# A change to a kernel

A Trainium2 kernel in raw Bass. Each change is traced through the code before it is run; then its result is given, and at the end why.

## The inputs

From the reference program:

~~~python
D_MODEL = 1024
BATCH = 1
SEQ = 512
DEPTH = 2
DEC_BATCH = 8
DEC_SEQ = 4
PAST_LEN = 2048
PAGE_SIZE = 128
N_EVEN = (DEPTH + 1) // 2
N_ODD = DEPTH // 2
CONV_K = 3
EPS = 1e-6
A_WIDTH = D_MODEL // 2
B_HEADS = 8
B_KV_HEADS = 2
B_GROUP = B_HEADS // B_KV_HEADS
B_HEAD_DIM = (D_MODEL // 2) // B_HEADS
WINDOW = 128
AB_SPLITS = [A_WIDTH, 2 * A_WIDTH, 3 * A_WIDTH, 3 * A_WIDTH + B_HEADS * B_HEAD_DIM,
             3 * A_WIDTH + (B_HEADS + B_KV_HEADS) * B_HEAD_DIM]
D_IN_AB = 3 * A_WIDTH + (B_HEADS + 2 * B_KV_HEADS) * B_HEAD_DIM
D_MIX_AB = A_WIDTH + B_HEADS * B_HEAD_DIM
C_HEADS = 8
C_DK = 128
C_DV = D_MODEL // C_HEADS
C_DK_T = C_HEADS * C_DK
C_DV_T = C_HEADS * C_DV
D_IN_C = 2 * C_DK_T + 2 * C_DV_T
HGRN_CHUNK = 64
D_FF = ((8 * D_MODEL // 3 + 255) // 256) * 256
kernel_name = 'hybrid_shortconv_swa_hgrn2_convffn_step'
_drawn_inputs = setup_inputs
def setup_inputs(seed: int = 0) -> dict:
    key = jax.random.key(seed)
    ks = jax.random.split(key, 24)
    f32 = jnp.float32
    def nrm(k, shape, scale=1.0):
        return scale * jax.random.normal(k, shape, f32)
    win_buf = min(WINDOW, PAST_LEN)
    return {
        'x_prompt': nrm(ks[0], (BATCH, SEQ, D_MODEL)),
        'x_sample': nrm(ks[1], (DEC_BATCH, DEC_SEQ, D_MODEL)),
        'state_conv_a': nrm(ks[2], (N_EVEN, DEC_BATCH, CONV_K - 1, A_WIDTH)),
        'cache_swa_k': nrm(ks[3], (N_EVEN, DEC_BATCH, win_buf, B_KV_HEADS, B_HEAD_DIM)),
        'cache_swa_v': nrm(ks[4], (N_EVEN, DEC_BATCH, win_buf, B_KV_HEADS, B_HEAD_DIM)),
        'state_hgrn': nrm(ks[5], (N_ODD, DEC_BATCH, C_HEADS, C_DK, C_DV), 0.3),
        'state_ffn_conv': nrm(ks[6], (DEPTH, DEC_BATCH, CONV_K - 1, D_FF), 0.5),
        'norm_mix_pre': 1.0 + nrm(ks[7], (DEPTH, D_MODEL), 0.02),
        'norm_mix_post': 1.0 + nrm(ks[8], (DEPTH, D_MODEL), 0.02),
        'norm_ffn_pre': 1.0 + nrm(ks[9], (DEPTH, D_MODEL), 0.02),
        'norm_ffn_post': 1.0 + nrm(ks[10], (DEPTH, D_MODEL), 0.02),
        'w_in_ab': nrm(ks[11], (N_EVEN, D_MODEL, D_IN_AB), D_MODEL ** -0.5),
        'conv_a_w': nrm(ks[12], (N_EVEN, CONV_K, A_WIDTH), CONV_K ** -0.5),
        'attn_sinks': nrm(ks[13], (N_EVEN, B_HEADS)),
        'w_out_ab': nrm(ks[14], (N_EVEN, D_MIX_AB, D_MODEL), D_MIX_AB ** -0.5),
        'w_in_c': nrm(ks[15], (N_ODD, D_MODEL, D_IN_C), D_MODEL ** -0.5),
        'hgrn_lb_logits': nrm(ks[16], (DEPTH, C_DK_T)),
        'hgrn_norm_g': 1.0 + nrm(ks[17], (N_ODD, C_DV), 0.02),
        'w_out_c': nrm(ks[18], (N_ODD, C_DV_T, D_MODEL), C_DV_T ** -0.5),
        'w_ffn_up': nrm(ks[19], (DEPTH, D_MODEL, 2 * D_FF), D_MODEL ** -0.5),
        'ffn_conv_w': nrm(ks[20], (DEPTH, CONV_K, D_FF), CONV_K ** -0.5),
        'w_ffn_down': nrm(ks[21], (DEPTH, D_FF, D_MODEL), D_FF ** -0.5),
    }
def setup_inputs(seed=0):
    import zlib
    import numpy as np
    out = dict(_drawn_inputs(seed))
    spreads = {}
    factors = {'norm_ffn_post': 2.914, 'hgrn_norm_g': 5.283}
    for name, (base, spread) in spreads.items():
        noise = np.random.default_rng([zlib.crc32(name.encode()), seed]).standard_normal(out[name].shape)
        drawn = base * np.exp(spread * noise) if base else spread * noise
        out[name] = __import__('jax').numpy.asarray(drawn.astype(out[name].dtype))
    for name, factor in factors.items():
        out[name] = (out[name] * factor).astype(out[name].dtype)
    return out
~~~

## The kernel

This version passes the check below. Parts that the changes do not touch are left out, as marked.

~~~python
from contextlib import ExitStack
import numpy as np
import concourse.bass as bass
from concourse import mybir
F32 = mybir.dt.float32
F32R = mybir.dt.float32r
I32 = mybir.dt.int32
ALU = mybir.AluOpType
ACT = mybir.ActivationFunctionType
AX_X = mybir.AxisListType.X
P = 128
D = 1024
TP, NB, TS = 512, 8, 4
T = TP + NB * TS
H = T // 2
KD = D // P
A_W = 512
CA = A_W // P
WIN = 128
NBLK = TP // WIN
HD = 64
GRP = 4
DFF = 2816
KF = DFF // P
KFH = KF // 2
HEADS = 8
CH = 128
NCH = TP // CH
SPANS = (64, 32, 16, 8)
EPS = 1e-6
F_FLOOR = 2e-9
NEG = -1e30
PHASES = [("in_ab", 18, 8), ("out_ab", 8, 8), ("up0", 2 * KF, 8), ("down0", 2 * KD, KFH),
          ("in_c", 4 * HEADS, 8), ("out_c", 8, 8), ("up1", 2 * KF, 8), ("down1", 2 * KD, KFH)]
UNIT0, TILE0, _n, _t = {}, {}, 0, 0
for _name, _units, _kt in PHASES:
    UNIT0[_name], TILE0[_name] = _n, _t
# ... lines 38 to 44 stand in the diff
V_LB = V_CONVF + 2 * 3 * KF
V_NG = V_LB + 16
V_SINK = V_NG + 1
# ... lines 48 to 50 left out
def gain_col(kind, layer):
    return V_GAIN + (kind * 2 + layer) * KD
def half_of(m):
    n, h = divmod(m, 2)
    kt = [k for name, u, k in PHASES if UNIT0[name] <= n < UNIT0[name] + u][0]
    first = (kt + 1) // 2
    return n, h, (0, first)[h], (first, kt - first)[h]
HALF = (KFH + 1) // 2 * P
class Steps:
    def __init__(self, sem):
        self.sem, self.n = sem, 0
    def mark(self, ins):
        ins.then_inc(self.sem, 1)
        self.n = self.n + 1
    def wait(self, eng):
        eng.wait_ge(self.sem, self.n)
def shape_tables():
# ... lines 68 to 71 left out
    bias = np.where(ok[:, None], -slopes[None, :, None] * dist[:, None], NEG).astype(np.float32)
# ... lines 73 to 91 left out
def build(nc, dram):
    ctx = ExitStack()
    def sb(name, shape, dt=F32, at=ctx):
        return at.enter_context(nc.sbuf_tensor(name, shape, dt))
    def bank(name):
        return ctx.enter_context(nc.psum_tensor(name, [P, 512], F32))
    def sem(name):
        return ctx.enter_context(nc.semaphore(name))
    with ctx:
        x = sb("x", [P, KD, T])
        rstd = sb("rstd", [P, T])
        S = [sb(f"scratch{i}", [P, T]) for i in range(4)]
        vec = sb("vec", [P, NV])
        lb = sb("lb", [P, 8, HEADS])
        eps = sb("eps", [P, 1])
        arrival = sb("arrival", [P, 6])
        ones = sb("ones", [P, P])
        ident = sb("ident", [P, P])
        sp = sb("sp", [P, NB, 2 + TS])
        st_f = sb("st_f", [P, 2, KF, NB, 2])
# ... lines 112 to 129 stand in the diff
                    v_sb = sb("v_sb", [P, T], F32, b)
                    kc = sb("kc", [P, NB, WIN + TS], F32, b)
                    vc = sb("vc", [P, NB, P], F32, b)
# ... lines 133 to 135 left out
                    bias = sb("bias", [P, 8, 2 * WIN], F32, b)
# ... lines 137 to 144 left out
                with ExitStack() as b:
# ... lines 146 to 149 left out
                    AT = sb("AT", [P, TP], F32, b)
# ... lines 151 to 160 left out
                    vbd = sb("vbd", [3 * NB * TS, NB, P], F32R, b)
                    own = sb("own", [3 * NB * TS, NB, P], F32, b)
                    masks = sb("masks", [P, 1 + len(SPANS), CH], I32, b)
# ... lines 164 to 173 stand in the diff
        half_done = sem("half_done")
        cols_done = sem("cols_done")
# ... lines 176 to 181 stand in the diff
        const_a = sem("const_a")
        const_c = sem("const_c")
        state0_in = sem("state0_in")
# ... lines 185 to 197 left out
        rescaled = sem("rescaled")
# ... lines 199 to 212 left out
        names = ("fl_ready", "sig_ready", "ff_ready", "lf_ready", "G_ready", "eG_ready", "qG_ready",
                 "kd_diff", "kd_exp", "kd_ready", "lev_diff", "lev_exp", "lev_ready", "diag_diff", "diag_exp",
                 "diag_ready", "al_done", "al_taken", "u_done", "us_done", "st_ready", "oc_done",
                 "osq_ready", "ostat_done", "ors_ready", "og_ready", "oy_ready", "oy_hi", "oy_lo",
                 "kdT_done", "kdT_hi", "kdT_copied", "v_hi", "v_lo", "vcT_done", "vcT_copied", "vbd_ready", "gn_ready",
                 "sg_ready", "gs_ready", "s0_scaled", "snew_ready", "lb_ready", "lb_done")
# ... lines 219 to 224 stand in the diff
            return ap.rearrange("p (b t) -> p b t", b=NB)
        def later(ap, span):
            return ap.rearrange("p (n a s) -> p n a s", a=2, s=span)[:, :, 1, :]
        R0, R1, R2 = [slice(i * NB * TS, (i + 1) * NB * TS) for i in range(3)]
        def halves_at(t, first):
            return {0: (), 1: (5, 6), 2: ()}.get(t, (t + 4,)) if first else (t + 4,)
        acc_v = [a[:, :, 0:H] for a in acc]
        block = ctx.enter_context(nc.Block())
        @block.sync
        def _(sp_q):
            def unit(name, u, i):
                n, kt_ = UNIT0[name] + u, half_of(2 * UNIT0[name])[3] + half_of(2 * UNIT0[name] + 1)[3]
                if not isinstance(i, int) or n + 4 * i >= 4:
                    sp_q.wait_ge(lo_ready, 2 * (n + 4 * i) - 6)
                src = dram["w_" + name]
# ... lines 240 to 267 left out
        def _(pe):
            def half(m, off, out, moving, kt_base, start, stop, tile_waits=None, ks=None, signal=1):
                n, half_, _, kts = half_of(m + off if isinstance(off, int) else m)
                slot = n % 2
                if ks is None or 0 in ks:
                    pe.wait_ge(lo_ready, m + 1 + off)
                for k in ks or range(kts):
                    cols = slice(half_ * HALF + k * P, half_ * HALF + (k + 1) * P)
                    kk_ = kt_base + k
                    if tile_waits is not None:
                        pe.wait_ge(*tile_waits(kk_))
                    passes = [(w_hi, moving[0]), (w_hi, moving[1]), (w_lo, moving[0])]
                    for q, (w, mv) in enumerate(passes):
                        for t in range(2):
                            mm = pe.matmul(acc[out][:, t, 0:H], w[slot][:, cols], mv[:, kk_, t * H:(t + 1) * H],
# ... lines 283 to 288 stand in the diff
            def last_half(m, moving, kt_base):
                n, half_, _, kts = half_of(m)
                pe.wait_ge(lo_ready, m + 1)
                for t in range(2):
                    for k in range(kts):
                        cols = slice(half_ * HALF + k * P, half_ * HALF + (k + 1) * P)
                        for q, (w, mv) in enumerate([(w_hi, moving[0]), (w_hi, moving[1]), (w_lo, moving[0])]):
                            mm = pe.matmul(acc[1][:, t, 0:H], w[n % 2][:, cols],
                                           mv[:, kt_base + k, t * H:(t + 1) * H],
                                           start=False, stop=k == kts - 1 and q == 2)
                    mm.then_inc((cols_done, half_done)[t], 1)
            def first_pair(name, norm):
                m = 2 * UNIT0[name]
                if TILE0[name]:
                    pe.wait_ge(evac, TILE0[name])
# ... lines 304 to 311 stand in the diff
                    for t in range(2):
                        if src is S[1] and t == 0 and norm % 2:
# ... lines 314 to 320 stand in the diff
            def tile_ready(norm):
                return lambda k: (h_ready, KD * norm + k + 1)
            h = (h_hi, h_lo)
            def values_transposed(part):
                if part == 0:
                    pe.wait_ge(evac, tile("in_ab", 5))
                    for n in range(NBLK):
                        mm = pe.transpose(A[2][:, n * P:(n + 1) * P], v_sb[:, n * P:(n + 1) * P], ident[:])
                else:
                    b0 = 4 * (part - 1)
                    if part == 2:
                        pe.wait_ge(vT_copied, 1)
                    for b in range(4):
                        c = TP + (b0 + b) * TS
                        mm = pe.transpose(A[4 - part][0:TS, b * P:(b + 1) * P], v_sb[:, c:c + TS], ident[:])
                mm.then_inc(vT_done, 1)
            def sample_scores():
# ... lines 338 to 340 left out
                for b in range(NB):
                    r = 32 * (b % 4)
                    mm = pe.matmul(A[b // 4][r:r + 32, 0:WIN + TS], qbd[:, b, :], kc[:, b, :], start=True, stop=True)
                mm.then_inc(s_done, 1)
            def sample_probs_transposed():
                pe.wait_ge(p_ready, 1)
                pe.wait_ge(vT_copied, 3)
                for c in range(2):
                    pe.transpose(A[2][:, c * P:(c + 1) * P], pr_s[:, c, 0:WIN], ident[:])
                    mm = pe.transpose(A[3][0:TS, c * P:(c + 1) * P], pr_s[:, c, WIN:WIN + TS], ident[:])
# ... lines 351 to 359 left out
            def scores(s):
# ... lines 361 to 364 left out
                for j in range(GRP):
                    mm = pe.matmul(A[j // 2][:, (j % 2) * 256 + lo_k:(j % 2) * 256 + 256],
# ... lines 367 to 369 left out
            def probs_transposed(s):
# ... lines 371 to 374 left out
                for c in range(1 if s < 2 else 0, 2):
                    for j in range(GRP):
                        mm = pe.transpose(A[2 + c][:, j * P:(j + 1) * P], pr[s % 2][:, j, c * WIN:(c + 1) * WIN], ident[:])
                mm.then_inc(pT_done, 1)
            def attention_out(s):
                n, g = divmod(s, 2)
                pe.wait_ge(pT_copied, 2 * s + 4)
                first = 1 if n == 0 else 0
                for c in range(first, 2):
                    mm = pe.matmul(A[2][64 * g:64 * g + 64, :], vtok[:, n - 1 + c, 64 * g:64 * g + 64], pT[:, c, :],
                                   start=c == first, stop=c == 1)
                mm.then_inc(o_done, 1)
# ... lines 387 to 395 left out
            first_pair("in_ab", 0)
            pe.wait_ge(const_in, 48)
            for u in range(2, 18):
                pe.wait_ge(evac, u - 1)
                for e in range(2):
                    m = 2 * u + e
# ... lines 402 to 420 stand in the diff
                def up(i, units):
# ... lines 422 to 428 stand in the diff
                    up(i, range(4))
                name = f"down{layer}"
                def down(i, peeled_first):
                    for tile in range(2):
                        pe.wait_ge(evac, TILE0[name] + tile - 1 + 2 * i)
                        for r in range(2):
# ... lines 435 to 445 stand in the diff
                down(KD // 2 - 1, False)
                stats(norm + 1)
            ffn(0)
            def levels(hd, which):
                b = (1, 2, 3, 0, 1)[which]
                lhs, rhs = (E2, E1) if which == 0 else (lev[which - 1], lev[which - 1])
                for c in range(NCH):
                    cs = slice(c * CH, (c + 1) * CH)
                    out, moving = A[b][:, cs], rhs[:, cs]
                    if which:
                        out = A[b][:, c * (CH // 2):(c + 1) * (CH // 2)]
                        moving = later(moving, SPANS[which - 1])
                    mm = pe.matmul(out, lhs[:, cs], moving, start=True, stop=True)
                mm.then_inc(C["al_done"], 1)
            def hgrn_tick(t, prev, cur):
# ... lines 461 to 501 left out
                if cur is not None:
# ... lines 503 to 510 left out
                        pe.wait_ge(evac, tile("in_c", 2) + 4 * cur)
# ... lines 512 to 515 left out
                    if t == 7:
# ... lines 517 to 519 left out
                        for c in range(NCH):
                            mm = pe.matmul(A[2][:, c * P:(c + 1) * P], kt[:, c, :], vt[:, c, :], start=True, stop=True)
                        mm.then_inc(C["u_done"], 1)
            def head(hd, prev, units):
                for u in units:
                    pe.wait_ge(evac, TILE0["in_c"] + u - 1 + 4 * hd)
# ... lines 526 to 532 left out
            def yc_ready(k):
                return (C["oy_lo"], k + 1)
            m = 2 * UNIT0["out_c"]
            for u in range(2):
                pe.wait_ge(evac, TILE0["out_c"] + u - 1)
# ... lines 538 to 549 stand in the diff
            step = Steps(act_step)
            def split(m, off):
                s = m + off if isinstance(off, int) else m
                if s >= 2 * UNITS:
                    return
                n, h_, kt0, kts = half_of(s)
                if h_ == 0:
                    act.wait_ge(raw_ready[n % 4], 16 * ((m // 2) // 4 + 1) + (off * 2))
                if not isinstance(off, int) or s >= 4:
                    act.wait_ge(half_done, m - 3 + off)
                cols = slice(kt0 * P, (kt0 + kts) * P)
                act.copy(w_hi[n % 2][:, h_ * HALF:h_ * HALF + kts * P], raw[n % 4][:, cols]).then_inc(hi_ready, 1)
            def buffer_free(norm, k):
                if not isinstance(k, int) or (KD - 1) * norm + k >= 2:
                    act.wait_ge(sq_added, (KD - 1) * norm - 1 + k)
            def norm_root(norm, out):
# ... lines 566 to 574 stand in the diff
                    act.activation(h_hi[:, k, :], x[:, k, :], ACT.Copy, scale=vec[:, k + col:k + col + 1]
                                   ).then_inc(h_hi_ready, 1)
                    if name == "in_ab" and k < 2:
                        split(2 * k, 0)
                        split(2 * k + 1, 0)
                    if k == (7 if name == "in_ab" else 6):
                        split(2 * UNIT0[name] + 4, 0)
# ... lines 582 to 587 left out
            normed(0, gain_col(MIX_PRE, 0), "in_ab", lambda k: act.wait_ge(x_in[k], 16))
# ... lines 589 to 642 left out
            for m in range(1, 36):
# ... lines 644 to 651 left out
                    act.wait_ge(evac, tile("in_ab", 7 + 3 * c))
# ... lines 653 to 655 left out
                    act.wait_ge(evac, tile("in_ab", 8 + 3 * c))
# ... lines 657 to 659 left out
                if m == 13:
                    act.wait_ge(evac, tile("in_ab", 4))
# ... lines 662 to 671 left out
            def out_tile(count, norm, k, e):
                buffer_free(norm, k)
                act.wait_ge(evac, count)
                act.activation(S[e][:], mix[:, k, :], ACT.Square).then_inc(sq_ready, 1)
            def last_out(norm):
                k = KD - 1
                buffer_free(norm, k)
                act.wait_ge(mix_cols, (norm + 1) // 2)
                act.activation(S[1][:, 0:H], mix[:, k, 0:H], ACT.Square).then_inc(sq_cols, 1)
                act.wait_ge(evac, TILE0[("out_ab", "down0", "out_c", "down1")[norm // 2]] + KD)
                act.activation(S[1][:, H:T], mix[:, k, H:T], ACT.Square).then_inc(sq_ready, 1)
            def out_phase(name, norm):
                for k in range(KD):
# ... lines 685 to 690 stand in the diff
            def boundary(post, pre_kind=None, layer=None, name=None):
                norm_root(post, S[3])
                if post == 3:
# ... lines 694 to 699 left out
                normed(pre, gain_col(pre_kind, layer), name, lambda k: act.wait_ge(x_new, KD * (pre - 1) + 1 + k))
            out_phase("out_ab", 1)
            boundary(1, FFN_PRE, 0, "up0")
            act.wait_ge(stored, 5 * 16)
            def ffn(layer):
                name = f"up{layer}"
                def up(i, s_off, first=False):
                    for u in range(2):
                        pair = CA + KF * layer + u + 2 * i
# ... lines 709 to 721 stand in the diff
                            if t == 2:
# ... lines 723 to 732 stand in the diff
                with act.Fori(1, KF // 2 - 1) as i:
                    up(i, 0)
                up(KF // 2 - 1, 8 * (KF // 2 - 1))
                name = f"down{layer}"
                def down(i, s_off):
                    for e in range(2):
                        last = e == 1 and s_off > 0
# ... lines 740 to 745 stand in the diff
                with act.Fori(0, KD // 2 - 1) as i:
                    down(i, 0)
                act.preload_act_table_set("natural_log_exp_and_others")
                down(KD // 2 - 1, 8 * (KD // 2 - 1))
                if layer == 0:
                    boundary(3, MIX_PRE, 1, "in_c")
# ... lines 752 to 757 left out
            def hgrn_tick(t, prev, cur):
                if prev is not None:
                    if t == 0:
# ... lines 761 to 765 left out
                        act.activation(sg[:], sg[:], ACT.Exp, scale=-1.0).then_inc(C["sg_ready"], 1)
# ... lines 767 to 773 left out
                    if t == 4:
                        act.wait_ge(C["ostat_done"], prev + 1)
                        for z in range(2):
                            step.mark(act.activation(S[3][:, z * H:(z + 1) * H], A[z][:, 0:H], ACT.Ln, bias=eps[:],
                                                       scale=1.0 / P))
# ... lines 779 to 847 left out
        def _(dve):
            step = Steps(dve_step)
            def split(m, off):
# ... lines 851 to 853 left out
                n, h_, kt0, kts = half_of(s)
                dve.wait_ge(hi_ready, m + 1 + off)
                cols, to = slice(kt0 * P, (kt0 + kts) * P), slice(h_ * HALF, h_ * HALF + kts * P)
                dve.tensor_tensor(w_lo[n % 2][:, to], raw[n % 4][:, cols], w_hi[n % 2][:, to], ALU.subtract
                                  ).then_inc(lo_ready, 1)
# ... lines 859 to 864 left out
            def conv(src, w0, w1, count, sample_count):
                dve.wait_ge(tap_ready, count + 1)
# ... lines 867 to 872 left out
                dve.scalar_tensor_tensor(y[:, 2:TP], src[:, 0:TP - 2], w0, y[:, 2:TP], ALU.mult, ALU.add)
                dve.scalar_tensor_tensor(ys, sp[:, :, 0:TS], w0, ys, ALU.mult, ALU.add).then_inc(conv_done, 1)
            dve.wait_ge(vec_in, 16)
            for k in range(KD):
                h_lo_tile(0, k, gain_col(MIX_PRE, 0))
                if k < 2:
# ... lines 879 to 889 stand in the diff
            def lower_bounds_a():
                l0, l1 = [vec[:, V_LB + HEADS * i:V_LB + HEADS * (i + 1)] for i in range(2)]
                step.mark(dve.tensor_tensor(lb[:, 0, :], l0, l1, ALU.max))
# ... lines 893 to 969 left out
            for m in range(3, 36):
                u = m // 2
                if m % 2 and m > 3:
                    dve.wait_ge(half_done, m + 1)
                    src, r2 = acc_v[u % 2], tok2(rstd[:])
                    c, r = divmod(u - 6, 3)
                    if u < 4:
                        dve.scalar_tensor_tensor(tok2(q_sb[:, u, :]), src, HD ** -0.5, r2, ALU.mult, ALU.mult
                                                 ).then_inc(evac, 1)
                    elif u < 6:
                        dve.tensor_tensor(tok2((k_sb, v_sb)[u - 4][:]), src, r2, ALU.mult).then_inc(evac, 1)
                    elif r == 0:
                        if c:
                            dve.wait_ge(g_ready, c)
                        dve.tensor_tensor(tok2(S[0][:]), src, r2, ALU.mult).then_inc(evac, 1)
                    elif r == 1:
                        dve.wait_ge(gate_ready, 2 * c + 1)
                        dve.tensor_tensor(tok2(S[3][:]), src, tok2(S[0][:]), ALU.mult).then_inc(evac, 1)
                    else:
                        dve.wait_ge(gate_ready, 2 * c + 2)
                        dve.tensor_tensor(tok2(S[0][:]), src, tok2(S[1][:]), ALU.mult).then_inc(evac, 1)
# ... lines 991 to 994 left out
                for f in extra.get(m, []):
                    f()
                if m >= 12 and (m - 12) % 6 == 5:
# ... lines 998 to 1006 stand in the diff
                    dve.tensor_copy(mix[:, KD - 1, t * H:(t + 1) * H], acc[1][:, t, 0:H]).then_inc(out, 1)
            def out_phase(name, post):
# ... lines 1009 to 1015 stand in the diff
            def boundary(post, layer, pre_kind=None, pre_layer=None, name=None):
                dve.wait_ge(rstd_ready, 2 * (post + 1))
                pre = (post + 1) // 2
                pg = gain_col(MIX_POST if post % 4 == 1 else FFN_POST, layer)
# ... lines 1020 to 1037 left out
            def ffn(layer):
                name = f"up{layer}"
                def first_unit(t):
                    pair = CA + KF * layer
                    if t == 1:
                        dve.wait_ge(sp_ready, pair)
                        dve.wait_ge(sq_added, (KD - 1) * (3 + 4 * layer))
                        first_pair(name, (S[0][:], S[3][:]))
                        dve.wait_ge(rstd_ready, 2 * (3 + 4 * layer))
                        dve.tensor_tensor(S[0][:], S[0][:], rstd[:], ALU.mult).then_inc(rescaled, 1)
                        dve.wait_ge(rescaled, RESCALED[name] + 1)
                    else:
                        split(2 * UNIT0[name] + 7, 0)
                        dve.wait_ge(gate_ready, pair + CA + 1)
                        dve.tensor_tensor(S[3][:], S[3][:], S[2][:], ALU.mult).then_inc(rescaled, 1)
                        dve.wait_ge(g_hi_ready, pair + 1)
                        dve.tensor_tensor(g_lo[:, 0, :], S[3][:], g_hi[:, 0, :], ALU.subtract).then_inc(g_ready, 1)
                def up(i, s_off, first=False):
                    for u in range(2):
                        j = u + 2 * i
                        pair = CA + KF * layer + j
                        w = V_CONVF + layer * 3 * KF
                        for t in range(4):
                            if first and u == 0 and t in (1, 3):
                                first_unit(t)
                                continue
# ... lines 1064 to 1078 stand in the diff
                base = step.n
                up(0, 0, True)
                per = step.n - base
                base = step.n
                with dve.Fori(1, KF // 2 - 1) as i:
                    step.n = base + per * (i - 1)
                    up(i, 0)
                step.n = base + per * (KF // 2 - 2)
                up(KF // 2 - 1, 8 * (KF // 2 - 1))
                name = f"down{layer}"
                def down(i, s_off):
                    for e in range(2):
                        for t in range(4):
# ... lines 1092 to 1098 stand in the diff
                down(KD // 2 - 1, 8 * (KD // 2 - 1))
                if layer == 0:
                    boundary(3, 0, MIX_PRE, 1, "in_c")
# ... lines 1102 to 1113 left out
            def states(prev, cur):
                dve.wait_ge(C["u_done"], cur + 1)
# ... lines 1116 to 1170 left out
                    dve.wait_ge(evac, tile("in_c", 0) + 4 * cur)
# ... lines 1172 to 1176 left out
                    dve.wait_ge(evac, tile("in_c", 3) + 4 * cur)
# ... lines 1178 to 1286 left out
        def _(pool):
# ... lines 1288 to 1331 left out
            pool.wait_ge(evac, tile("in_ab", 3))
# ... lines 1333 to 1340 left out
            pool.wait_ge(evac, tile("in_ab", 4))
# ... lines 1342 to 1356 left out
            for m in range(12, 36):
                c, r = divmod(m - 12, 6)
                if r == 1:
                    pool.wait_ge(evac, tile("in_ab", 6 + 3 * c))
                    pool.tensor_tensor(S[0][:], S[0][:], rstd[:], ALU.mult).then_inc(gate_ready, 1)
                if r == 3:
                    conv_side(S[3], lambda: st_a[:, c, :, :], lambda: tail_a[:, c, :], c, tile("in_ab", 7 + 3 * c))
                if r == 4:
                    pool.wait_ge(conv_done, c + 1)
                    pool.tensor_tensor(S[1][:], S[1][:], rstd[:], ALU.mult).then_inc(gate_ready, 1)
# ... lines 1367 to 1370 left out
            def ffn(layer):
                base = step.n
                def gate(j, ready, count):
                    pair = CA + KF * layer + j
                    conv_side(S[0], lambda: st_f[:, layer, j, :, :], lambda: tail_f[:, layer, j, :], pair, count, ready)
                    pool.wait_ge(act_done, KF * layer + j + 1)
                    pool.tensor_tensor(S[2][:], S[2][:], rstd[:], ALU.mult).then_inc(gate_ready, 1)
# ... lines 1378 to 1384 stand in the diff
                    step.wait(pool)
                    for out, state in (("o_ca", tail_a), ("o_cs", st_a), ("o_fp", tail_f), ("o_fs", st_f)):
                        pool.dma_start(dram[out], state[:]).then_inc(conv_states_out, 16)
                pool.wait_ge(evac, tile(f"up{layer}", 2 * KF - 1))
                add_squares(3 + 4 * layer)
                add_squares(4 + 4 * layer, post=True)
            ffn(0)
            def hgrn(prev, cur):
# ... lines 1393 to 1398 left out
                if cur is not None:
                    for l in range(3):
                        key_level(l, cur)
                        if l == 0:
# ... lines 1403 to 1405 left out
                            if prev is None:
                                pool.wait_ge(rescaled, RESCALED["in_c"] + 2)
                            pool.wait_ge(evac, tile("in_c", 1) + 4 * cur)
# ... lines 1409 to 1436 left out
def _layouts(a):
    f = {k: np.asarray(v) for k, v in a.items()}
    xt = np.concatenate([f["x_prompt"][0], f["x_sample"].reshape(NB * TS, D)], 0).T
    def units(w, cols, kt=8):
# ... lines 1441 to 1446 left out
    pair = [np.concatenate([j * HD + h0, (GRP + j) * HD + h0]) for j in range(GRP)]
# ... lines 1448 to 1460 left out
    def cols(v):
# ... lines 1462 to 1475 left out
_OUTS = {"o_x": (P, KD, T), "o_kp": (P, WIN), "o_ks": (P, NB, WIN), "o_vp": (WIN, P), "o_vs": (NB, WIN, P),
         "o_ca": (P, CA, 2), "o_cs": (P, CA, NB, 2), "o_fp": (P, 2, KF, 2), "o_fs": (P, 2, KF, NB, 2),
         "o_sp": (HEADS, P, P), "o_ss": (HEADS, P, NB, P)}
# ... lines 1479 to 1485 stand in the diff
        arrays["in_" + name] = a
        dram[name] = nc.dram_tensor("in_" + name, a.shape, mybir.dt.from_np(a.dtype), kind="ExternalInput").ap()
    for name, shape in _OUTS.items():
        dram[name] = nc.dram_tensor(name, shape, F32, kind="ExternalOutput").ap()
# ... lines 1490 to 1502 left out
~~~

## The check

Each version is built for the chip and then run in the instruction-level simulator with its race detector on. The run must end, and the outputs must be finite and agree with the reference within bounds. A version can fail by a data race, a semaphore race, a deadlock, NaN or inf, wrong values, a read of memory that it has not written, or a refusal by the build. The simulator fills memory that was never written with NaN and refuses most reads of bytes that still belong to an earlier tile. The race detector takes semaphore waits and drains, with what follows from them, as order. Queue order serves between TensorE's matmuls and transposes, except in the row-tile case below; on another engine it does not order a compute instruction's write after an earlier compute instruction's read, whatever the distance. It also counts as data races, when nothing orders them, two engines on one PSUM bank and 32-partition quadrant, reads included; two matmuls from different row tiles of one tiling mode into one bank and quadrant; and two Pool instructions in which different Q7 cores both read or both write the same 16 partitions, the cores being counted from each operand's start partition. A wait on an engine's compute instruction covers its earlier compute instructions. Most reads of SBUF or PSUM bytes last written under another tensor's name are refused, padding included.

## Change 1, to the kernel above

~~~diff
--- before.py
+++ after.py
@@ -38,7 +38,10 @@
     _n += _units
     _t += _units if _kt == 8 else _units // 2
 UNITS = _n
-RESCALED = {"in_ab": 0, "up0": 2, "in_c": 4, "up1": 6}
+WIDE = (("out_ab", KD - 1), ("up0", 2 * KF), ("down0", KD - 1), ("out_c", KD - 1), ("up1", 2 * KF), ("down1", KD - 1))
+CROSS0 = {name: sum(c for _, c in WIDE[:i]) for i, (name, _) in enumerate(WIDE)}
+W0, W1 = 364, 360
+RESCALED = {"in_ab": 0, "up0": 2, "in_c": 2 + 2 * KF, "up1": 4 + 2 * KF}
 V_GAIN = 0
 V_CONVA = V_GAIN + 64
 V_CONVF = V_CONVA + 3 * CA
@@ -112,18 +115,19 @@
         tail_f = sb("tail_f", [P, 2, KF, 2])
         st_a = sb("st_a", [P, CA, NB, 2])
         tail_a = sb("tail_a", [P, CA, 2])
+        cross = [sb(f"cross{i}", [P, T]) for i in range(2)]
         raw = [sb(f"raw{i}", [P, KFH * P]) for i in range(4)]
         w_hi = [sb(f"w_hi{i}", [P, KFH * P], F32R) for i in range(2)]
         w_lo = [sb(f"w_lo{i}", [P, KFH * P], F32R) for i in range(2)]
         with ExitStack() as at:
-            h_hi = sb("h_hi", [P, KD, T], F32R, at)
-            h_lo = sb("h_lo", [P, KD, T], F32R, at)
+            h_pair = sb("h_pair", [P, KD, 2, T], F32R, at)
+            h_hi, h_lo = h_pair[:, :, 0, :], h_pair[:, :, 1, :]
         with ExitStack() as at:
+            over = sb("mix_rest", [P, KD, T], F32, at)
             mix = sb("mix", [P, KD, T], F32, at)
-            over = sb("mix_rest", [P, KD, T], F32, at)
             with ExitStack() as a:
-                y_hi = sb("y_hi", [P, KD, T], F32R, a)
-                y_lo = sb("y_lo", [P, KD, T], F32R, a)
+                y_pair = sb("y_pair", [P, KD, 2, T], F32R, a)
+                y_hi, y_lo = y_pair[:, :, 0, :], y_pair[:, :, 1, :]
                 with ExitStack() as b:
                     q_sb = sb("q_sb", [P, GRP, T], F32, b)
                     k_sb = sb("k_sb", [P, T], F32, b)
@@ -164,10 +168,11 @@
                     mask_s = sb("mask_s", [NB * TS, NB * TS], I32, b)
                     keep = sb("keep", [P, T], F32, b)
             with ExitStack() as a:
-                g_hi = sb("g_hi", [P, KF, T], F32R, a)
-                g_lo = sb("g_lo", [P, KF, T], F32R, a)
+                g_pair = sb("g_pair", [P, KF, 2, T], F32R, a)
+                g_hi, g_lo = g_pair[:, :, 0, :], g_pair[:, :, 1, :]
         acc = [ctx.enter_context(nc.psum_tensor(f"acc{i}", [P, 2, 512], F32)) for i in range(2)]
         A = [bank(f"aux{i}") for i in range(4)]
+        wide = [(acc[i][:, 0, :], acc[i][:, 1, :], A[i]) for i in range(2)]
         raw_ready = [sem(f"raw_ready{i}") for i in range(4)]
         hi_ready = sem("hi_ready")
         lo_ready = sem("lo_ready")
@@ -176,6 +181,7 @@
         mix_cols = sem("mix_cols")
         sq_cols = sem("sq_cols")
         evac = sem("evac")
+        cross_ready = sem("cross_ready")
         x_in = [sem(f"x_in{k}") for k in range(KD)]
         vec_in = sem("vec_in")
         const_in = sem("const_in")
@@ -219,6 +225,8 @@
         C = {n: sem(n) for n in names}
         def tile(name, i):
             return TILE0[name] + i + 1
+        def crossed(name, i):
+            return CROSS0[name] + i + 1
         def tok2(ap):
             return ap.rearrange("p (a b) -> p a b", a=2)
         def sample(ap, n=TS):
@@ -283,6 +291,27 @@
                                            start=start and k == 0 and q == 0, stop=stop and k == kts - 1 and q == 2)
                 if signal:
                     mm.then_inc(half_done, signal)
+            def wide_half(m, off, out, pair, kt_base, start, stop, tile_waits=None, ks=None, signal=1):
+                n, half_, _, kts = half_of(m + off if isinstance(off, int) else m)
+                slot = n % 2
+                b0, b1, b2 = wide[out]
+                if ks is None or 0 in ks:
+                    pe.wait_ge(lo_ready, m + 1 + off)
+                for k in ks or range(kts):
+                    cols = slice(half_ * HALF + k * P, half_ * HALF + (k + 1) * P)
+                    kk_ = kt_base + k
+                    if tile_waits is not None:
+                        pe.wait_ge(*tile_waits(kk_))
+                    both = pair[:, kk_, :, :].rearrange("p a t -> p (a t)")
+                    first, last = start and k == 0, stop and k == kts - 1
+                    for i, (b, c) in enumerate(((b0, W0), (b1, W0), (b2, W1))):
+                        pe.matmul(b[:, 0:c], w_hi[slot][:, cols], both[:, i * W0:i * W0 + c], start=first,
+                                  stop=last and i == 1, skip_group_check=True)
+                    for t, b in enumerate((b0[:, 0:H], b2[:, W1 - H:W1])):
+                        mm = pe.matmul(b, w_lo[slot][:, cols], both[:, t * H:(t + 1) * H], start=False, stop=last,
+                                       skip_group_check=True)
+                if signal:
+                    mm.then_inc(half_done, signal)
             def keep_warm(n):
                 for _ in range(n):
                     pe.matmul(A[3][:, 0:P], ones[:], ones[:], start=True, stop=True)
@@ -304,8 +333,12 @@
                 for k in range(8):
                     e = k // 4
                     for u in range(2):
-                        half(m + 2 * u + e, 0, u, h, 4 * e, e == 0, e == 1, tile_ready(norm // 2) if u == 0 else None,
-                             ks=[k % 4], signal={(0, 3): 1, (0, 7): 1, (1, 7): 2}.get((u, k), 0))
+                        rest = dict(tile_waits=tile_ready(norm // 2) if u == 0 else None, ks=[k % 4],
+                                    signal={(0, 3): 1, (0, 7): 1, (1, 7): 2}.get((u, k), 0))
+                        if name in CROSS0:
+                            wide_half(m + 2 * u + e, 0, u, h_pair, 4 * e, e == 0, e == 1, **rest)
+                        else:
+                            half(m + 2 * u + e, 0, u, h, 4 * e, e == 0, e == 1, **rest)
                 stats(norm)
             def stats(norm):
                 for src, ready, count in ((S[2], sq_added, KD - 1), (S[1], sq_ready, KD)):
@@ -314,7 +347,7 @@
                             pe.wait_ge(sq_cols, (norm + 1) // 2)
                         else:
                             pe.wait_ge(ready, count * (norm + 1))
-                        mm = pe.matmul(A[t][:, 0:H], ones[:], src[:, t * H:(t + 1) * H], start=src is S[2],
+                        mm = pe.matmul(A[2 + t][:, 0:H], ones[:], src[:, t * H:(t + 1) * H], start=src is S[2],
                                        stop=src is S[1])
                         if src is S[1]:
                             mm.then_inc(stat_done, 1)
@@ -402,19 +435,21 @@
                     half(m, 0, u % 2, h, 4 * e, e == 0, e == 1)
                     for f in extra.get(m, []):
                         f()
-            def out_phase(name, moving, norm, ready, first=0):
+            def out_phase(name, norm, ready, first=0):
                 for tile in range(first, KD):
                     pe.wait_ge(evac, TILE0[name] + tile - 1)
                     for e in range(2):
                         m = 2 * (UNIT0[name] + tile) + e
                         if tile == KD - 1 and e == 1:
-                            last_half(m, moving, 4)
-                            continue
-                        half(m, 0, tile % 2, moving, 4 * e, e == 0, e == 1, ready if tile == 0 else None)
+                            last_half(m, (y_hi, y_lo), 4)
+                        elif tile == KD - 1:
+                            half(m, 0, tile % 2, (y_hi, y_lo), 0, True, False)
+                        else:
+                            wide_half(m, 0, tile % 2, y_pair, 4 * e, e == 0, e == 1, ready if tile == 0 else None)
                 stats(norm)
             def yb_ready(k):
                 return (yb_lo, 9) if k < GRP else (g_ready, k - GRP + 1)
-            out_phase("out_ab", (y_hi, y_lo), 1, yb_ready)
+            out_phase("out_ab", 1, yb_ready)
             def ffn(layer):
                 name = f"up{layer}"
                 norm = 2 + 4 * layer
@@ -422,7 +457,7 @@
                     for u in units:
                         pe.wait_ge(evac, TILE0[name] + u - 1 + 4 * i)
                         for e in range(2):
-                            half(2 * (UNIT0[name] + u) + e, 8 * i, u % 2, h, 4 * e, e == 0, e == 1)
+                            wide_half(2 * (UNIT0[name] + u) + e, 8 * i, u % 2, h_pair, 4 * e, e == 0, e == 1)
                 first_pair(name, norm)
                 up(0, (2, 3))
                 with pe.Fori(1, KF // 2) as i:
@@ -435,11 +470,15 @@
                             if peeled_first and tile == 0:
                                 pe.wait_ge(g_ready, CA + KF * layer + (KFH, KF)[r])
                             for e in range(2):
-                                if isinstance(i, int) and i == KD // 2 - 1 and (tile, r, e) == (1, 1, 1):
-                                    last_half(2 * (UNIT0[name] + 3) + 1 + 8 * i, (g_hi, g_lo), KFH + 6)
-                                    continue
-                                half(2 * (UNIT0[name] + 2 * tile + r) + e, 8 * i, tile, (g_hi, g_lo),
-                                     KFH * r + 6 * e, r == 0 and e == 0, r == 1 and e == 1)
+                                m, off = 2 * (UNIT0[name] + 2 * tile + r) + e, 8 * i
+                                where = (KFH * r + 6 * e, r == 0 and e == 0, r == 1 and e == 1)
+                                if isinstance(i, int) and i == KD // 2 - 1 and tile == 1:
+                                    if (r, e) == (1, 1):
+                                        last_half(m + off, (g_hi, g_lo), KFH + 6)
+                                    else:
+                                        half(m, off, tile, (g_hi, g_lo), *where)
+                                else:
+                                    wide_half(m, off, tile, g_pair, *where)
                 down(0, True)
                 with pe.Fori(1, KD // 2 - 1) as i:
                     down(i, False)
@@ -538,12 +577,12 @@
                 for e in range(2):
                     for t in ((0,), (1, 2), (3,), (4,))[2 * u + e]:
                         hgrn_tick(t, HEADS - 1, None)
-                    half(m + 2 * u + e, 0, u, (y_hi, y_lo), 4 * e, e == 0, False, yc_ready if u == 0 else None,
+                    wide_half(m + 2 * u + e, 0, u, y_pair, 4 * e, e == 0, False, yc_ready if u == 0 else None,
                          ks=range(4 - e), signal=int(m + 2 * u + e == m))
             for u in range(2):
-                half(m + 2 * u + 1, 0, u, (y_hi, y_lo), 4, False, True, yc_ready if u == 0 else None,
-                     ks=[3], signal=1 + u)
-            out_phase("out_c", (y_hi, y_lo), 5, None, first=2)
+                wide_half(m + 2 * u + 1, 0, u, y_pair, 4, False, True, yc_ready if u == 0 else None,
+                          ks=[3], signal=1 + u)
+            out_phase("out_c", 5, None, first=2)
             ffn(1)
         @block.scalar
         def _(act):
@@ -566,9 +605,13 @@
                 for t in range(2):
                     cols = slice(t * H, (t + 1) * H)
                     act.wait_ge(stat_done, 2 * norm + t + 1)
-                    step.mark(act.activation(out[:, cols], A[t][:, 0:H], ACT.Ln, bias=eps[:], scale=1.0 / D))
+                    step.mark(act.activation(out[:, cols], A[2 + t][:, 0:H], ACT.Ln, bias=eps[:], scale=1.0 / D))
                     step.wait(act)
                     act.activation(out[:, cols], out[:, cols], ACT.Exp, scale=-0.5).then_inc(rstd_ready, 1)
+            def cross_out(done, i):
+                act.wait_ge(half_done, done)
+                act.copy(cross[i][:, 0:T - W1], wide[i][1][:, T - W0:W0])
+                act.copy(cross[i][:, T - W1:T], wide[i][2][:, 0:W1]).then_inc(cross_ready, 1)
             def normed(pre, col, name, arrived):
                 for k in range(KD):
                     arrived(k)
@@ -685,6 +728,8 @@
                     split(2 * (UNIT0[name] + k) + 4, 0)
                     if k == KD - 1:
                         last_out(norm)
+                    else:
+                        cross_out(2 * (UNIT0[name] + k) + 2, k % 2)
                     split(2 * (UNIT0[name] + k) + 5, 0)
                     if k < KD - 1:
                         out_tile(tile(name, k), norm, k, k % 2)
@@ -709,13 +754,14 @@
                         for t in range(4):
                             for q in halves_at(t, first and u == 0):
                                 split(2 * UNIT0[name] + 4 * u + q + s_off, 8 * i if s_off == 0 else 0)
-                            if t == 1 and u == 0 and first:
+                            if first and u == 0 and t == 1:
+                                for z in range(2):
+                                    cross_out(2 * (UNIT0[name] + z) + 2, z)
                                 norm_root(2 + 4 * layer, rstd)
+                            elif t % 2 and not (first and u == 0):
+                                cross_out(2 * UNIT0[name] + 4 * u + t + 1 + 8 * i, t // 2)
                             if t == 1:
-                                if first and u == 0:
-                                    act.wait_ge(rescaled, RESCALED[name] + 1)
-                                else:
-                                    act.wait_ge(evac, tile(name, 2 * u) + 4 * i)
+                                act.wait_ge(rescaled, RESCALED[name] + 2 * u + 1 + 4 * i)
                                 w = V_CONVF + (layer * 3 + 2) * KF
                                 act.activation(S[1][:], S[0][:], ACT.Copy, scale=vec[:, bass.ds(w + u + 2 * i, 1)]
                                                ).then_inc(tap_ready, 1)
@@ -723,10 +769,7 @@
                                 act.wait_ge(conv_done, pair + 1)
                                 act.activation(S[2][:], S[1][:], ACT.Gelu_apprx_tanh).then_inc(act_done, 1)
                             if t == 3:
-                                if first and u == 0:
-                                    act.wait_ge(rescaled, RESCALED[name] + 2)
-                                else:
-                                    act.wait_ge(evac, tile(name, 2 * u + 1) + 4 * i)
+                                act.wait_ge(rescaled, RESCALED[name] + 2 * u + 2 + 4 * i)
                                 act.copy(g_hi[:, u + 2 * i, :], S[3][:]).then_inc(g_hi_ready, 1)
                 up(0, 0, True)
                 act.preload_act_table_set("gelu_apprx_tanh_and_others")
@@ -740,6 +783,8 @@
                         for t in range(4):
                             if last and t == 3:
                                 last_out(3 + 4 * layer)
+                            elif t == 3:
+                                cross_out(2 * UNIT0[name] + 4 * e + 4 + 8 * i, e)
                             split(2 * UNIT0[name] + 4 * e + t + 4 + s_off, 8 * i if s_off == 0 else 0)
                         if not last:
                             out_tile(tile(name, e) + 2 * i, 3 + 4 * layer, 2 * i + e, e)
@@ -879,11 +924,19 @@
                     split(2 * k, 0)
                     split(2 * k + 1, 0)
             split(4, 0)
+            def wide_out(out, i, count):
+                dve.wait_ge(cross_ready, count)
+                dve.tensor_tensor(out[:, 0:W0], wide[i][0][:, 0:W0], cross[i][:, 0:W0], ALU.add)
+                return dve.tensor_tensor(out[:, W0:T], wide[i][1][:, 0:T - W0], cross[i][:, W0:T], ALU.add
+                                         ).then_inc(evac, 1)
             def first_pair(name, outs):
                 m = 2 * UNIT0[name]
                 for u, out in enumerate(outs):
-                    dve.wait_ge(half_done, m + 2 * u + 2)
-                    dve.tensor_copy(tok2(out), acc_v[u]).then_inc(evac, 1)
+                    if name in CROSS0:
+                        wide_out(out, u, crossed(name, u))
+                    else:
+                        dve.wait_ge(half_done, m + 2 * u + 2)
+                        dve.tensor_copy(tok2(out), acc_v[u]).then_inc(evac, 1)
                 for q in halves_at(1, True):
                     split(m + q, 0)
                 dve.wait_ge(evac, TILE0[name] + 2)
@@ -998,9 +1051,8 @@
                     c = (m - 12) // 6
                     dve.wait_ge(g_hi_ready, c + 1)
                     dve.tensor_tensor(y_lo[:, GRP + c, :], S[0][:], y_hi[:, GRP + c, :], ALU.subtract).then_inc(g_ready, 1)
-            def out_tile(u_done, out, k):
-                dve.wait_ge(half_done, u_done)
-                dve.tensor_copy(tok2(mix[:, k, :]), acc_v[out]).then_inc(evac, 1)
+            def out_tile(count, out, k):
+                wide_out(mix[:, k, :], out, count)
             def last_out(u_done, post):
                 for t, (done, count, out) in enumerate(((cols_done, post, mix_cols), (half_done, u_done, evac))):
                     dve.wait_ge(done, count)
@@ -1009,7 +1061,7 @@
                 for k in range(KD):
                     split(2 * (UNIT0[name] + k) + 4, 0)
                     if k < KD - 1:
-                        out_tile(2 * (UNIT0[name] + k) + 2, k % 2, k)
+                        out_tile(crossed(name, k), k % 2, k)
                     else:
                         last_out(2 * (UNIT0[name] + k) + 2, post)
                     split(2 * (UNIT0[name] + k) + 5, 0)
@@ -1064,15 +1116,19 @@
                             for q in halves_at(t, first and u == 0):
                                 split(2 * UNIT0[name] + 4 * u + q + s_off, 8 * i if s_off == 0 else 0)
                             if t == 1:
-                                dve.wait_ge(half_done, 2 * UNIT0[name] + 4 * u + 2 + 8 * i)
                                 dve.wait_ge(sp_ready, pair)
-                                dve.tensor_tensor(tok2(S[0][:]), acc_v[0], tok2(rstd[:]), ALU.mult).then_inc(evac, 1)
+                                wide_out(S[0], 0, crossed(name, 2 * u) + 4 * i)
+                                dve.wait_ge(evac, tile(name, 2 * u) + 4 * i)
+                                dve.tensor_tensor(S[0][:], S[0][:], rstd[:], ALU.mult).then_inc(rescaled, 1)
                             if t == 2:
+                                dve.wait_ge(rescaled, RESCALED[name] + 2 * u + 1 + 4 * i)
                                 conv(S[0], col(w, j), col(w + KF, j), pair, pair)
                             if t == 3:
-                                dve.wait_ge(half_done, 2 * UNIT0[name] + 4 * u + 4 + 8 * i)
+                                wide_out(S[3], 1, crossed(name, 2 * u + 1) + 4 * i)
                                 dve.wait_ge(gate_ready, pair + CA + 1)
-                                dve.tensor_tensor(tok2(S[3][:]), acc_v[1], tok2(S[2][:]), ALU.mult).then_inc(evac, 1)
+                                dve.wait_ge(evac, tile(name, 2 * u + 1) + 4 * i)
+                                dve.tensor_tensor(S[3][:], S[3][:], S[2][:], ALU.mult).then_inc(rescaled, 1)
+                                dve.wait_ge(rescaled, RESCALED[name] + 2 * u + 2 + 4 * i)
                                 dve.wait_ge(g_hi_ready, pair + 1)
                                 dve.tensor_tensor(g_lo[:, j, :], S[3][:], g_hi[:, j, :], ALU.subtract
                                                   ).then_inc(g_ready, 1)
@@ -1092,7 +1148,7 @@
                             if t == 3 and e == 1 and s_off > 0:
                                 last_out(2 * UNIT0[name] + 8 + s_off, 2 + 2 * layer)
                             elif t == 3:
-                                out_tile(2 * UNIT0[name] + 4 * e + 4 + 8 * i, e, 2 * i + e)
+                                out_tile(crossed(name, e) + 2 * i, e, 2 * i + e)
                             split(2 * UNIT0[name] + 4 * e + t + 4 + s_off, 8 * i if s_off == 0 else 0)
                 with dve.Fori(0, KD // 2 - 1) as i:
                     down(i, 0)
@@ -1378,7 +1434,7 @@
                 gate(0, rescaled, RESCALED[f"up{layer}"] + 1)
                 with pool.Fori(1, KF) as j:
                     step.n = base + 3 * j
-                    gate(j, evac, tile(f"up{layer}", 0) + 2 * j)
+                    gate(j, rescaled, RESCALED[f"up{layer}"] + 1 + 2 * j)
                 step.n = base + 3 * KF
                 if layer == 1:
                     pool.wait_ge(sp_ready, CA + 2 * KF)
@@ -1479,7 +1535,7 @@
 def kernel(**inputs):
     import concourse.bacc as bacc
     from concourse.bass_utils import run_bass_kernel_spmd
-    nc = bacc.Bacc("TRN2", target_bir_lowering=False, num_devices=1)
+    nc = bacc.Bacc("TRN2", target_bir_lowering=False, num_devices=1, dynamic_dma_scratch_size=2048)
     arrays, dram = {}, {}
     for name, a in {**_layouts(inputs), **shape_tables()}.items():
         a = np.ascontiguousarray(a)
~~~

### Trace

1. Hunks in order.
- Constants: `WIDE`, `CROSS0`, `W0, W1 = 364, 360`, new `RESCALED`.
- SBUF: `cross` (2 x 2176 bytes per partition); `h_pair`, `y_pair`, `g_pair` hold hi and lo side by side per tile; `over` is now placed before `mix`.
- PSUM: `wide[i]` is the two banks of `acc[i]` plus `A[i]`. New semaphore `cross_ready` and helper `crossed`.
- PE: `wide_half`; `first_pair`, `out_phase`, `up`, `down` and the `out_c` opening use it; `stats` moves from A[t] to A[2+t].
- ACT: `norm_root` reads A[2+t]; `cross_out`; waits moved from `evac` to `rescaled`.
- DVE: `wide_out`, two adds per tile, used in pairs, up and out tiles.
- Pool: `gate` waits `rescaled`. Build: DMA scratch of 2048 bytes.

2. Do the columns of `wide_half` line up? T=544 and H=272, and `both` is 1088 wide. b0 gets hi 0:364. b1 gets hi 364:544 in columns 0:180 and lo 0:184 in 180:364. b2 gets lo 184:544 in 0:360. The w_lo passes put hi 0:272 on b0 columns 0:272, and hi 272:544 on b2 columns 88:360; column 88 of b2 is token 184+88=272. `cross[:, 0:184]` takes b1[180:364] and `cross[:, 184:544]` takes b2[0:360]. `wide_out` adds b0 to 0:364 and b1[0:180] to 364:544. All three products are counted once. Each bank gets `start` once, and its later passes accumulate.

3. Are the counts right? CROSS0: out_ab 0, up0 7, down0 51, out_c 58, up1 65, down1 109. In `up`, u=0, i=1, t=1: ACT `cross_out(2*UNIT0+2+8, 0)`, and DVE `crossed(name,0)+4` is the fifth crossing of the phase, since the first trip makes four. In `down`, the last trip i=3, e=0 asks CROSS0+7, the seventh. RESCALED advances 44 per FFN: 2+44=46 for in_c, then two more, 48 for up1. `gate(j)` waits RESCALED+1+2j, the S[0] product of unit j. These agree.

4. Can ACT and DVE stall each other? In `up` u=0, i=1, t=1, ACT's split of half 5 needs half_done 2 of that trip, then `cross_out` needs the same 2. DVE then takes cross_ready. PE starts the unit two later after `evac`. No cycle is seen.

5. Can S[3] be overwritten early, now that `wide_out(S[3], ...)` stands before the `gate_ready` wait? ACT's g_hi read is closed by the previous trip's `dve.wait_ge(g_hi_ready, pair + 1)`. DVE's own `g_lo` read precedes the S[0] adds, and `dve.wait_ge(evac, tile(name, 2 * u) + 4 * i)` at t=1 waits on a later DVE instruction, which covers it. S[0] read by `conv` is covered by the `rescaled` wait at t=3 before the next trip.

6. Can `cross[i]` be rewritten while DVE reads it? ACT waits half_done of tile k+2, whose first matmul waited `evac` of tile k, which the second add of `wide_out` increments. Closed. Each add has one PSUM input and one SBUF input, which VectorE permits.

7. Do the new overlays hold? h_pair is 34816 bytes; `mix_rest` takes the first 17408 and `mix` the second. h tile 4 covers mix tiles 0 and 1 and is written after x_new reaches 5; tile 7 covers mix 6 and 7 after 8. This is safe on the printed waits. Space grows by 4352 bytes while the scratch argument shrinks; the total cannot be formed.

8. Who else uses A[0] and A[1] while they are third banks? In out_ab, tile 0 waits `yb_lo` and `g_ready`, downstream of attention. In up and down the statistics have moved to A[2] and A[3], so those banks are free.

9. The `out_c` opening is different. Its order on PE is: tick 0; `wide_half` u=0,e=0; ticks 1 and 2; u=0,e=1 for k 0..2; tick 3; u=1,e=0; tick 4; u=1,e=1; then k=3 for both. The ticks are `hgrn_tick(t, HEADS - 1, None)`, the tail of head 7. Before the change the halves wrote only `acc`. Now u=0 writes A[0] and u=1 writes A[1].

10. Does head 7's tail use those banks? ACT tick 4 prints `act.wait_ge(C["ostat_done"], prev + 1)` and then reads `A[z][:, 0:H]` for z=0,1 with Ln. It is unchanged. So PE puts head 7's mean squares into A[0] and A[1]. The PE tick that does so is left out, but the only printed ticks with prev=7 and no current head are 0 to 4 here. Chained to the head's output and its squares, it falls among them.

11. Try each place. If it is in tick 0, u=0,e=0 then overwrites A[0]. If in tick 1 or 2, u=0,e=1 follows on A[0]. If in tick 3, u=1,e=0 follows on A[1] with start. If in tick 4, u=1,e=1 follows on A[1]. Each following half comes before the k=3 halves.

12. Does a printed wait hold that following half behind ACT's Ln? Its waits are `lo_ready` m+1, `evac` TILE0-1 or TILE0, and for u=0 `oy_lo` up to 7, all heads before head 7. None names head 7's normalisation; only the later k=3 half waits `oy_lo` 8, which follows it. `lo_ready` could order it only if ACT issued that split after tick 4; those split lines are left out, but the interleaving is meant to run these halves ahead of that tail. So PE writes a bank and quadrants that ACT reads, unordered. The Trainium skill's PSUM page states that two engines on one bank and quadrant collide, whatever the columns.

13. A second consequence: from tick 1 onward, the statistics matmul lands in A[0] after u=0 began accumulating there. If it carries start, the skill's zero-region rule clears that bank's bits and partial lo sums are lost, giving finite wrong values.

14. Weighing: arithmetic, counts, overlays and the FFN loops close. The fault is the `out_c` opening sharing A[0] and A[1] with head 7's tail. The race is expected to be reported first, during the run; wrong values would show only at the comparison. The remaining doubt is the hidden tick lines.

Verdict before the run: it fails with a data race (chance of passing: 7 in 100).

### Result

The version failed with a data race.

~~~text
PsumBankConflict: PSUM bank conflict (core 0): DVE READ(aux0) and the earlier PE WRITE(aux0) both use PSUM bank 4, partitions 0-31, and nothing orders them: the earlier instruction is PE instruction #6014 and engine DVE is only synchronized with PE instructions through #6000.
Prior Instruction I-3845 :  PE Matmult out=[dt.float32@aux0_set+88:[[512, 128], [1, 272]]] in=[dt.float32r@y_pair_set+5712:[[8704, 128], [1, 272]], dt.float32r@w_lo0_set+896:[[1408, 128], [1, 128]]] start_tensor_calc=False stop_tensor_calc=False tile_size=(128, 128) tile_position=(0, 0) 
Current Instruction I-8224 : DVE TensorCopy wait:S[al_taken]>=46 out=[dt.float32@arrival_set+3:[[6, 32], [1, 1]]] in=[dt.float32@aux0_set:[[512, 32], [1, 1]]] 
~~~

## Trying a fix

Steps 9 to 12 found it. The write is `wide_half` with u=0, e=1, k=1 (`y_pair_set+5712`, tile 5; `w_lo0_set+896`) into `A[0]`, aux0. The reader is a left-out DVE copy into `arrival` waiting `al_taken` 46, likely in head 7's work, rather than step 12's Ln.

~~~diff
--- before.py
+++ after.py
@@ -39,5 +39,5 @@
     _t += _units if _kt == 8 else _units // 2
 UNITS = _n
-WIDE = (("out_ab", KD - 1), ("up0", 2 * KF), ("down0", KD - 1), ("out_c", KD - 1), ("up1", 2 * KF), ("down1", KD - 1))
+WIDE = (("out_ab", KD - 1), ("up0", 2 * KF), ("down0", KD - 1), ("out_c", KD - 3), ("up1", 2 * KF), ("down1", KD - 1))
 CROSS0 = {name: sum(c for _, c in WIDE[:i]) for i, (name, _) in enumerate(WIDE)}
 W0, W1 = 364, 360
@@ -578,8 +578,8 @@
                     for t in ((0,), (1, 2), (3,), (4,))[2 * u + e]:
                         hgrn_tick(t, HEADS - 1, None)
-                    wide_half(m + 2 * u + e, 0, u, y_pair, 4 * e, e == 0, False, yc_ready if u == 0 else None,
+                    half(m + 2 * u + e, 0, u, (y_hi, y_lo), 4 * e, e == 0, False, yc_ready if u == 0 else None,
                          ks=range(4 - e), signal=int(m + 2 * u + e == m))
             for u in range(2):
-                wide_half(m + 2 * u + 1, 0, u, y_pair, 4, False, True, yc_ready if u == 0 else None,
+                half(m + 2 * u + 1, 0, u, (y_hi, y_lo), 4, False, True, yc_ready if u == 0 else None,
                           ks=[3], signal=1 + u)
             out_phase("out_c", 5, None, first=2)
@@ -729,5 +729,5 @@
                     if k == KD - 1:
                         last_out(norm)
-                    else:
+                    elif name != "out_c" or k > 1:
                         cross_out(2 * (UNIT0[name] + k) + 2, k % 2)
                     split(2 * (UNIT0[name] + k) + 5, 0)
@@ -1061,6 +1061,9 @@
                 for k in range(KD):
                     split(2 * (UNIT0[name] + k) + 4, 0)
-                    if k < KD - 1:
-                        out_tile(crossed(name, k), k % 2, k)
+                    if name == "out_c" and k < 2:
+                        dve.wait_ge(half_done, 2 * (UNIT0[name] + k) + 2)
+                        dve.tensor_copy(tok2(mix[:, k, :]), acc_v[k]).then_inc(evac, 1)
+                    elif k < KD - 1:
+                        out_tile(crossed(name, k - 2 if name == "out_c" else k), k % 2, k)
                     else:
                         last_out(2 * (UNIT0[name] + k) + 2, post)
~~~

The two opening tiles of out_c again write only `acc`, so head 7's tail keeps aux0 and aux1. Tile 2, the first wide one, waits for `lo_ready` and `evac` raised after that tail. The crossings of out_c fall to five, so `CROSS0` gives up1 63 and down1 107, and the first crossed tile asks 59. The remaining risk is a hidden reader or a later fault in layer 1, whose printed loops match layer 0. Chance of passing: 85 in 100.

The patched version passed the check.

The pass bears out that the third banks of the `out_c` opening made the reported fault. The patch takes out aux0 and aux1 together, so it does not show that aux1 alone would have failed. The version was not run on a chip. It cures the fault and gives up the wide form for two of that phase's tiles, keeping five. That the `arrival` copy belongs to head 7, and that tile 2's waits follow the tail, rest on left-out lines. No run tested the count edits alone. Another cure, not run, would be to issue ticks 0 to 4 first and then wait on head 7's `oy_lo` before the first wide half, at the cost of the interleaving. That wait could not stand before the ticks, since head 7's normalisation is inferred to need the matmuls in them, and PE would then wait for its own later work.

## Why change 1 failed

The rule is the checker's, and the Trainium skill's PSUM page has it too: two engines on one bank and quadrant must be ordered, at whatever columns. The page describes errors and wrong data on trn2, so a chip is exposed at least where the accesses overlap (not run). The first passing kernel had no such order either; it was protected because the halves in its opening never wrote `A`.

The trace in hindsight. The trace's forecast was right. Steps 9 to 12 decided it: the opening's third bank against head 7's tail, with no printed wait between. The reported write is likely the half that step 11 names in "u=0,e=1 follows on A[0]"; which tick holds the mean-squares matmul was not shown. The "only" in step 12 is too strong: DVE raises `lo_ready`, so a DVE split placed after a wait on work that follows ACT's Ln would order the half too. The partner differs: step 12 argued from ACT's Ln, whereas the message names a DVE copy of aux0; whether the Ln also collides was not run. Steps 10 to 12 inferred left-out tick and split lines, and step 8 leaned on unseen attention lines; the failing run confirms the missing order for aux0 only. Step 13's second fault, lost partial sums, stayed conditional and was not run; the patched version lacks it, since the halves in its opening write only `acc`.

To carry over. When a matmul helper gains an extra PSUM bank, list at each call site what else is interleaved there and which other engines still read or write that bank in the same quadrants, and find the wait that orders them.
